# A change to a kernel

A Trainium2 kernel in raw Bass. Each change is traced through the code before it is run; then its result is given, and at the end why.

## The inputs

From the reference program:

~~~python
D_MODEL = 1024
BATCH = 1
SEQ = 512
DEPTH = 2
CTX_LEN = 256
GRID_W = 64
N_POOL_GROUPS = 4
POOL_GROUP = 128
POOL_WIDTH = N_POOL_GROUPS * POOL_GROUP
POOL_WINDOWS = (2, 4, 8, 16)
GLA_HEADS = 4
GLA_DK = 64
GLA_DV = 128
GLA_KW = GLA_HEADS * GLA_DK
GLA_VW = GLA_HEADS * GLA_DV
GATE_RANK = 16
GATE_TAU = 16.0
CHUNK = 64
D_FF = 2816
N_MOD = 9
EPS = 1e-6
OFF_K = 0
OFF_V = OFF_K + GLA_KW
OFF_AF = OFF_V + GLA_VW
OFF_AB = OFF_AF + GATE_RANK
OFF_Q = OFF_AB + GATE_RANK
OFF_R = OFF_Q + GLA_KW
OFF_POOL = OFF_R + GLA_VW
OFF_GP = OFF_POOL + POOL_WIDTH
OFF_GG = OFF_GP + D_MODEL
IN_COLS = OFF_GG + D_MODEL
kernel_name = "hybrid_pool_gla_macaron_dit"
_drawn_inputs = setup_inputs
def setup_inputs(seed: int = 0) -> dict:
    key = jax.random.key(seed)
    ks = jax.random.split(key, 24)
    f32 = jnp.float32
    L = DEPTH
    def nrm(k, shape, fan):
        return jax.random.normal(k, shape, f32) * (fan ** -0.5)
    def near_one(k, shape):
        return 1.0 + 0.02 * jax.random.normal(k, shape, f32)
    def small(k, shape, s):
        return s * jax.random.normal(k, shape, f32)
    return {
        "x": jax.random.normal(ks[0], (BATCH, SEQ, D_MODEL), f32),
        "c": jax.random.normal(ks[1], (BATCH, D_MODEL), f32),
        "ctx": jax.random.normal(ks[2], (BATCH, CTX_LEN, D_MODEL), f32),
        "c_ctx": jax.random.normal(ks[3], (D_MODEL,), f32),
        "w_mod": nrm(ks[4], (L, D_MODEL, N_MOD * D_MODEL), D_MODEL),
        "b_mod": small(ks[5], (L, N_MOD * D_MODEL), 0.02),
        "norm_w": near_one(ks[6], (L, 3, D_MODEL)),
        "ffn1_up": nrm(ks[7], (L, D_MODEL, 2 * D_FF), D_MODEL),
        "ffn1_down": nrm(ks[8], (L, D_FF, D_MODEL), D_FF),
        "w_in": nrm(ks[9], (L, D_MODEL, IN_COLS), D_MODEL),
        "w_af_up": nrm(ks[10], (L, GATE_RANK, GLA_KW), GATE_RANK),
        "b_af": small(ks[11], (L, GLA_KW), 0.1),
        "w_ab_up": nrm(ks[12], (L, GATE_RANK, GLA_KW), GATE_RANK),
        "b_ab": small(ks[13], (L, GLA_KW), 0.1),
        "gla_norm_w": near_one(ks[14], (L, GLA_DV)),
        "pool_w": nrm(ks[15], (L, N_POOL_GROUPS, POOL_GROUP, POOL_GROUP), POOL_GROUP),
        "pool_scale": near_one(ks[16], (L, POOL_WIDTH)),
        "w_br_pool": nrm(ks[17], (L, POOL_WIDTH, D_MODEL), POOL_WIDTH),
        "w_br_gla": nrm(ks[18], (L, GLA_VW, D_MODEL), GLA_VW),
        "w_out": nrm(ks[19], (L, D_MODEL, D_MODEL), D_MODEL),
        "ffn2_up": nrm(ks[20], (L, D_MODEL, 2 * D_FF), D_MODEL),
        "ffn2_down": nrm(ks[21], (L, D_FF, D_MODEL), D_FF),
        "final_norm_w": near_one(ks[22], (D_MODEL,)),
    }
def setup_inputs(seed=0):
    import zlib
    import numpy as np
    out = dict(_drawn_inputs(seed))
    spreads = {}
    factors = {'b_af': 3.124, 'b_ab': 3.597, 'gla_norm_w': 8.0, 'pool_scale': 6.014, 'final_norm_w': 2.82}
    for name, (base, spread) in spreads.items():
        noise = np.random.default_rng([zlib.crc32(name.encode()), seed]).standard_normal(out[name].shape)
        drawn = base * np.exp(spread * noise) if base else spread * noise
        out[name] = __import__('jax').numpy.asarray(drawn.astype(out[name].dtype))
    for name, factor in factors.items():
        out[name] = (out[name] * factor).astype(out[name].dtype)
    return out
~~~

## The kernel

This version passes the check below. Parts that the changes do not touch are left out, as marked.

~~~python
from contextlib import ExitStack
import numpy as np
import concourse.bass as bass
from concourse import mybir
P = 128
D = 1024
SEQ = 512
CTX = 256
NT = SEQ + CTX
DEPTH = 2
GRID_W = 64
GRID_H = SEQ // GRID_W
# ... lines 13 to 33 left out
DC = D // P
# ... lines 35 to 38 left out
MODJ = MODC // 2
START_JOBS = 2 * DC // 2
THIRDS = ((0, 8), (8, 8), (16, 6))
SQ_ADDED = DC - 2
# ... lines 43 to 59 left out
BOTH = ((0, SEQ), (SEQ, CTX))
LATENT = ((0, SEQ),)
# ... lines 62 to 85 stand in the diff
        for ffn in range(2):
            first = layer == 0 and ffn == 0
# ... lines 88 to 94 stand in the diff
                if s == len(slots) - 1:
# ... lines 96 to 103 left out
    two = lambda what, off, i: [(what, off + (2 * i + s) * P, P, 2 * i + s) for s in range(2)]
# ... lines 105 to 112 left out
def parts_of(kind, layer, what=None):
    if layer == DEPTH - 1 and (kind in ("gates", "out") or what in ("q", "r", "u")):
        return LATENT
    return BOTH
def phase_parts(ph):
    return ph["parts"]
def build(nc, t):
    plan = make_plan()
    ctx = ExitStack()
    def sem(name):
        return ctx.enter_context(nc.semaphore(name))
# ... lines 124 to 126 left out
    wraw = sb("wraw", [P, 4, DC, P])
    whi = sb("whi", [P, 2, DC, P], F32R)
    wlo = sb("wlo", [P, 2, DC, P], F32R)
# ... lines 130 to 134 left out
    gate = sb("gate", [P, 2 * DC])
# ... lines 136 to 138 left out
    rstd = sb("rstd", [P, NT])
    tok = sb("tok", [P, HEADS * NBLK])
    class Layout:
        def __init__(self):
            self.stack, self.n = ExitStack(), 0
        def __call__(self, name, shape, dt=F32):
            return self.stack.enter_context(nc.sbuf_tensor(name, shape, dt))
        def skip(self, kib, name):
            return self(name, [P, kib * 256])
        def done(self):
            self.stack.close()
    lay = Layout()
    hhi = lay("hhi", [P, DC * NT], F32R)
    hlo = lay("hlo", [P, DC * NT], F32R)
    mhi = lay("mhi", [P, DC * NT], F32R)
    mlo = lay("mlo", [P, DC * NT], F32R)
# ... lines 155 to 159 left out
    lay = Layout()
# ... lines 161 to 166 left out
    lay = Layout()
    lay.skip(96, "pad_ffn")
    ssq = lay("ssq", [P, NT])
    sq = lay("sq", [P, 2, NT])
# ... lines 171 to 173 left out
    modraw = lay("modraw", [P, 2, DC, 2 * P])
# ... lines 175 to 180 stand in the diff
    rsil = lay("rsil", [P, 4, NT])
# ... lines 182 to 194 left out
    lay = Layout()
# ... lines 196 to 205 left out
    lay = Layout()
# ... lines 207 to 209 left out
    lay = Layout()
# ... lines 211 to 213 left out
    lay = Layout()
# ... lines 215 to 217 left out
    ps = ctx.enter_context(nc.psum_tensor("ps", [P, 8 * 512], F32))
    def bank(b, c0=0, n=512):
        return ps[:, 512 * b + c0:512 * b + c0 + n]
    def pair_ps(b, s, part, rows=P):
        t0, n = part
        c = 512 * (3 * b + s) if t0 == 0 else 512 * (3 * b + 2) + CTX * s
        return ps[0:rows, c:c + n]
    w_loaded = [sem(f"w_loaded{i}") for i in range(4)]
    hi_split = sem("hi_split")
    lo_split = sem("lo_split")
    w_used = sem("w_used")
    pair_free = sem("pair_free")
# ... lines 230 to 236 left out
    set_up = sem("set_up")
# ... lines 238 to 247 left out
    mod_sum = sem("mod_sum")
# ... lines 249 to 254 stand in the diff
    bc_ready = sem("bc_ready")
    ht_ready = sem("ht_ready")
# ... lines 257 to 295 left out
    def repeat(eng, start, end, first, body):
# ... lines 297 to 301 left out
        elif end > start:
# ... lines 303 to 310 stand in the diff
    def at_least(eng, s, value):
        if not isinstance(value, int) or value > 0:
            eng.wait_ge(s, value)
# ... lines 314 to 319 left out
    class Steps:
        def __init__(self, eng, s):
            self.eng, self.s, self.n = eng, s, 0
        def link(self, ins):
            self.n += 1
            ins.then_inc(self.s, 1)
# ... lines 326 to 344 stand in the diff
    def m_base_merge(l):
        return m_base(l, 1) - DC
    def h_base(a):
        return 2 * DC * a - DC * max(0, a - (4 * DEPTH - 2)) + DC * max(0, a - (4 * DEPTH - 1))
    def follows_norm(ph):
        return ph["kind"] in ("proj", "gates") or (ph["kind"] == "up" and ph["third"] == 0)
    def second_unit(ph):
        unit = ph["unit"] + 1
        return unit, unit % 4, unit % 2
# ... lines 354 to 358 left out
        unit, misc = u0, MISC * l
        for n, units in enumerate(proj_pairs()):
# ... lines 361 to 367 left out
                outs = [(pt, pair_ps(pair % 2, s, pt)) for pt in parts_of("proj", l, what)]
# ... lines 369 to 475 left out
    def w_load_count(unit, slot4):
        return 4 * unit + (16 - 4 * slot4)
    def proj_scalar(act, steps, l, u0, p0, split_hi):
        unit, misc = u0, MISC * l
        for n, units in enumerate(proj_pairs()):
# ... lines 481 to 575 left out
        unit, misc = u0, MISC * l
        for n, units in enumerate(proj_pairs()):
# ... lines 578 to 702 left out
        buf = gates_phase(l)["pair"] % 2
# ... lines 704 to 718 left out
    with ctx:
        block = ctx.enter_context(nc.Block())
# ... lines 721 to 727 stand in the diff
                    sp.wait_ge(mod_step, DC * 2 * (job - START_JOBS - 1))
                sp.dma_start(modraw[:, buf], wm[layer][:, :, ds((job - layer * MODJ) * 2 * P, 2 * P)]
                             ).then_inc(mod_loaded[buf], 16)
            def load_unit(unit, slot, src, k, cols=P):
                at_least(sp, lo_split, unit - 3)
                sp.dma_start(wraw[:, slot, 0:k, 0:cols], src).then_inc(w_loaded[slot], 16)
# ... lines 734 to 745 left out
            for ph in plan:
# ... lines 747 to 771 left out
                for a, b, jobs in segments(ph):
                    def body(i, jobs=jobs):
                        nxt = sp.snap((i + 1) * P) if kind == "gates" else 0
                        for h in range(2):
                            for s in range(2):
# ... lines 777 to 784 left out
                                elif h == 0:
                                    src, k = w_in[:, :, ds(OFF_GP + s * D - P + nxt, P)], DC
                                else:
# ... lines 788 to 795 stand in the diff
            sp.wait_ge(stored, 16 * XBLK)
# ... lines 797 to 811 stand in the diff
                pe.wait_ge(lo_split, unit + 2)
                for n_pt, pt in enumerate(parts):
# ... lines 814 to 817 left out
                    for k, s in order:
# ... lines 819 to 821 left out
                        for w, a in ((whi, hhi), (whi, hlo), (wlo, hhi)):
                            o = pair_ps(buf, s, LATENT[0])[:, t0:t0 + n] if halves else pair_ps(buf, s, pt)
                            opens, closes = (t0 == 0, t0 > 0) if halves else (t0 == 0 or s == 0, t0 == 0 or s == 1)
                            mm = nc.tensor.matmul(
# ... lines 826 to 828 left out
                                skip_group_check=True)
# ... lines 830 to 849 stand in the diff
                for pt in parts:
# ... lines 851 to 858 stand in the diff
                    for h in range(2):
# ... lines 860 to 880 left out
            pe.wait_ge(cond_ready, 1)
# ... lines 882 to 888 stand in the diff
                    mm.then_inc(bc_ready, 1)
# ... lines 890 to 898 left out
            transpose_first_mod(START_JOBS // 2 - 1)
# ... lines 900 to 914 stand in the diff
                parts = phase_parts(ph)
# ... lines 916 to 921 left out
                for a, b, jobs in segments(ph):
                    def body(i, jobs=jobs):
                        for h in range(2):
                            pair, buf = p0 + 2 * i + h, (p0 + h) % 2
                            at_least(pe, pair_free, pair - 1)
                            if is_split_ahead(ph, i, h, 1):
# ... lines 928 to 932 left out
                                first_pair(u0, buf, norm_parts(ph), h_base(4 * l + (2 if kind == "gates" else 3 * ph["ffn"])),
                                           between, second_half(n_ph))
# ... lines 935 to 946 stand in the diff
                                if kind == "up":
                                    mm = unit_products(unit, slot, DC, hhi, hlo, outs, None)
                                elif kind == "down":
                                    wait = (m_ready, m_before + 1) if first else None
# ... lines 951 to 960 left out
                                mm.then_inc(w_used, 1)
                            if jobs:
                                mod_sums(j0 + 2 * i + h, (j0 + h) % 2)
# ... lines 964 to 971 stand in the diff
                at_least(pe, out_row, j - 1)
# ... lines 973 to 975 left out
# ... lines 976 to 985 stand in the diff
                nc.scalar.activation(sq[:, (j if isinstance(j, int) else 0) % 2, 0:c], x[:, ds(j * NT, c)],
                                     ACT.Square).then_inc(sq_ready, 1)
            def root(n, parts):
                act.wait_ge(var_ready, n + 1)
                b, nb = parts[0][0] // P, sum(pt[1] for pt in parts) // P
                nc.scalar.activation(tok[:, b:b + nb], bank(7, 256 + b, nb), ACT.Sqrt, bias=eps[:, 0:1],
                                     scale=1.0 / D).then_inc(std_ready, 1)
            def hi_chunk(i, a, l, which, parts, tmp):
# ... lines 994 to 996 left out
                sh = cond_of(parts[c]) * DEPTH * MODC + l * MODC + 3 * which * DC + j
# ... lines 998 to 1004 stand in the diff
# ... lines 1005 to 1023 left out
            for n_ph, ph in enumerate(plan):
# ... lines 1025 to 1033 left out
                for a, b, jobs in segments(ph):
                    def body(i, jobs=jobs):
                        for h in range(2):
                            pair, buf = p0 + 2 * i + h, (p0 + h) % 2
                            unit = u0 + 4 * i + 2 * h
                            for s in range(1, 3):
# ... lines 1040 to 1051 stand in the diff
                                    ins = nc.scalar.activation(stmp[:, h, pt[0]:pt[0] + pt[1]], pair_ps(buf, 0, pt), ACT.Silu)
                                ins.then_inc(silu_done, 1)
                                act.wait_ge(pair_free, pair + 1)
# ... lines 1055 to 1066 left out
                            elif kind == "gates":
                                act.wait_ge(merge_ready, DC * l + i + 1)
                                col = act.snap((i + 1) * NT)
                                nc.scalar.activation(mhi[:, ds(col - NT, c)], mf[:, 1, ds(col - NT, c)],
                                                     ACT.Copy).then_inc(mhi_done, 1)
# ... lines 1072 to 1091 stand in the diff
                act.wait_ge(out_t, j + 1)
                nc.scalar.activation(orow[:, :, j * P:(j + 1) * P], bank(j % 2).rearrange("p (b n) -> p b n", b=XBLK),
                                     ACT.Copy).then_inc(out_row, 1)
        @block.vector
        def _(dve):
            steps = Steps(dve, dve_step)
            def split_lo(unit, slot4, slot2):
                dve.wait_ge(hi_split, unit + 1)
                nc.vector.tensor_tensor(wlo[:, slot2], wraw[:, slot4], whi[:, slot2].bitcast(F32),
                                        ALU.subtract).then_inc(lo_split, 1)
            def mod_accumulate(job, buf, ks):
# ... lines 1103 to 1105 left out
                for k in ks:
                    for c in range(2):
# ... lines 1108 to 1110 left out
                        else:
                            dve.wait_ge(mod_step, 2 * DC * (job - START_JOBS) + 2 * k - 1 + c)
                            ins = nc.vector.scalar_tensor_tensor(
# ... lines 1114 to 1124 left out
            def reciprocals(n, parts):
                dve.wait_ge(std_ready, n + 1)
                b, nb = parts[0][0] // P, sum(pt[1] for pt in parts) // P
                nc.vector.reciprocal(tok[:, b:b + nb], tok[:, b:b + nb]).then_inc(rec_ready, 1)
# ... lines 1129 to 1145 left out
            def amplitudes(l, which):
                dve.wait_ge(mod_done, mod_needed(l, 3 * which + 2))
                for e in range(2):
                    sc = e * DEPTH * MODC + l * MODC + (3 * which + 1) * DC
                    steps.link(nc.vector.scalar_tensor_tensor(
                        out=amul[:, e * DC:(e + 1) * DC], in0=modv[:, sc:sc + DC], scalar=1.0,
                        in1=vecs[:, l, ROW_NORM + which * DC:ROW_NORM + (which + 1) * DC],
                        op0=ALU.add, op1=ALU.mult))
# ... lines 1154 to 1172 left out
            def norm_step(i, a, l, which, parts, tmp, factor):
                if i < DC * len(parts):
                    scaled(i, a, parts, tmp, factor)
                if i:
                    rest(i - 1, a, l, which, parts, tmp)
# ... lines 1178 to 1186 stand in the diff
            for l in range(DEPTH):
# ... lines 1188 to 1198 left out
            for n_ph, ph in enumerate(plan):
# ... lines 1200 to 1202 left out
                if kind == "proj":
                    proj_vector(dve, steps, l, u0, p0, split_lo)
                    gla_vector(dve, steps, l, u0, lambda i: norm_step(
                        i, 4 * l + 2, l, 1, parts_of("gates", l),
# ... lines 1207 to 1213 stand in the diff
                        g0 = e * DEPTH * MODC + l * MODC + w * DC
# ... lines 1215 to 1218 left out
                for a, b, jobs in segments(ph):
                    def body(i, jobs=jobs):
                        for h in range(2):
                            pair, buf = p0 + 2 * i + h, (p0 + h) % 2
# ... lines 1223 to 1231 stand in the diff
                                split_lo(unit + 2, (u0 + 2 * h + 2) % 4, u0 % 2)
                            if jobs:
                                mod_accumulate(job, (j0 + h) % 2, range(DC // 2, DC))
                            if kind == "up":
                                dve.wait_ge(silu_done, s0 + 2 * i + h + 1)
                                at_least(dve, m_ready, m0 + 2 * i + h - 1)
                                for pt in parts:
                                    ins = nc.vector.tensor_tensor(mtmp[:, h, pt[0]:pt[0] + pt[1]], pair_ps(buf, 1, pt),
# ... lines 1240 to 1245 left out
                            elif kind in ("down", "out"):
                                dve.wait_ge(w_used, unit + 2)
                                for s in range(2):
                                    n = 4 * i + 2 * h + s
                                    for t0, m in parts:
                                        e = cond_of((t0, m))
                                        ins = nc.vector.scalar_tensor_tensor(
                                            out=x[:, ds(n * NT + t0, m)], in0=pair_ps(buf, s, (t0, m)),
# ... lines 1254 to 1266 stand in the diff
                                dve.wait_ge(w_used, unit + 2)
                                dve.wait_ge(pair_free, pair)
                                for s in range(2):
                                    for t0, m in parts:
                                        v = mf[:, s, ds(i * NT + t0, m)]
                                        ins = nc.vector.tensor_tensor(v, pair_ps(buf, s, (t0, m)), v, ALU.mult)
# ... lines 1273 to 1277 left out
                                nc.vector.tensor_tensor(mlo[:, ds(i * NT, c)], mf[:, 1, ds(i * NT, c)],
                                                        mhi[:, ds(i * NT, c)].bitcast(F32),
                                                        ALU.subtract).then_inc(m_ready, 1)
# ... lines 1281 to 1299 stand in the diff
                at_least(dve, out_t, j - 1)
                nc.vector.scalar_tensor_tensor(out=htmp[:, j % 2, 0:SEQ], in0=x[:, j * NT:j * NT + SEQ],
                                               scalar=vecs[:, 1, ROW_X1 + j:ROW_X1 + j + 1], in1=ps[:, 3072:3072 + SEQ],
                                               op0=ALU.mult, op1=ALU.mult).then_inc(ht_ready, 1)
# ... lines 1304 to 1314 stand in the diff
                    "p (r c) -> p r c", c=n + w)[:, :, a:b]
# ... lines 1316 to 1326 left out
            def pool_groups(l, p0):
                pool.wait_ge(s_mix, 16 * 5 * (l + 1))
                for g, w in enumerate(WINDOWS):
# ... lines 1330 to 1357 left out
                    ins = nc.gpsimd.tensor_tensor(tokens, free, tokens, ALU.subtract)
                    if l < DEPTH - 1:
# ... lines 1360 to 1368 left out
                            steps.link(nc.gpsimd.tensor_tensor(free[:, :, a:b], sums[:, :, a:b], rec, ALU.mult))
# ... lines 1370 to 1382 stand in the diff
                    pool_groups(l, p0)
# ... lines 1384 to 1393 left out
                    for h in range(HEADS):
                        pool.wait_ge(o_used, o_before(l, h // 2) + blocks(l))
                        nc.gpsimd.tensor_tensor(rsil[:, h, 0:c], bsum[:, h, 0:c], rsil[:, h, 0:c],
# ... lines 1397 to 1407 stand in the diff
def constants():
# ... lines 1409 to 1436 left out
~~~

## The check

Each version is built for the chip and then run in the instruction-level simulator with its race detector on. The run must end, and the outputs must be finite and agree with the reference within bounds. A version can fail by a data race, a semaphore race, a deadlock, NaN or inf, wrong values, a read of memory that it has not written, or a refusal by the build. The simulator fills memory that was never written with NaN and refuses most reads of bytes that still belong to an earlier tile.

## Change 1, to the kernel above

~~~diff
--- before.py
+++ after.py
@@ -62,24 +62,19 @@
 LATENT_HALVES = ((0, SEQ // 2), (SEQ // 2, SEQ // 2))
 def make_plan():
     plan, unit, pair, job = [], 0, 0, START_JOBS
-    def add(kind, layer, pairs, ffn=0, third=0, jobs=0, units=None, parts=BOTH, half=None):
+    def add(kind, layer, pairs, ffn=0, third=0, jobs=0, units=None, parts=BOTH, ahead=None):
         nonlocal unit, pair, job
         units = 2 * pairs if units is None else units
-        plan.append(dict(kind=kind, layer=layer, ffn=ffn, third=third, unit=unit, pair=pair, parts=parts, half=half,
+        plan.append(dict(kind=kind, layer=layer, ffn=ffn, third=third, unit=unit, pair=pair, parts=parts, ahead=ahead,
                          pairs=pairs, units=units, job=job if plan else job - 2, jobs=jobs))
         unit, pair, job = unit + units, pair + pairs, job + jobs
-    def add_halves(kind, layer, ffn, halves, **more):
-        for half, part in enumerate(halves):
-            add(kind, layer, DC // 2, ffn, parts=(part,), half=half, **more)
     def add_ffn(layer, ffn, jobs):
         end = layer == DEPTH - 1 and ffn == 1
         parts = LATENT if end else BOTH
         for t, (_, n) in enumerate(THIRDS):
             add("up", layer, n, ffn, t, jobs[2 * t], parts=parts)
-            if t < len(THIRDS) - 1 or end:
-                add("down", layer, DC // 2, ffn, t, jobs[2 * t + 1], parts=parts)
-            else:
-                add_halves("down", layer, ffn, BOTH, third=t)
+            add("down", layer, DC // 2, ffn, t, jobs[2 * t + 1], parts=parts,
+                ahead=BOTH if t == len(THIRDS) - 1 and not end else None)
     left = DEPTH * MODJ - START_JOBS
     slots = [n for _, k in THIRDS for n in (k, DC // 2)]
     for layer in range(DEPTH):
@@ -88,7 +83,8 @@
             if ffn == 1:
                 add("proj", layer, 9, units=17)
                 add("gates", layer, 2 * DC, parts=parts_of("gates", layer))
-                add_halves("out", layer, 0, parts_of("out", layer) if layer < DEPTH - 1 else LATENT_HALVES)
+                add("out", layer, DC // 2, parts=parts_of("out", layer),
+                    ahead=BOTH if layer < DEPTH - 1 else LATENT_HALVES)
             jobs = []
             for s, n in enumerate(slots):
                 room = n if not first else n - 2 if s == 0 else n
@@ -175,6 +171,11 @@
     macc = lay("macc", [P, 2, 2, 2 * P])
     lay.done()
     lay = Layout()
+    lay.skip(123, "pad_more")
+    whi_more = lay("whi_more", [P, 2, DC, P], F32R)
+    wlo_more = lay("wlo_more", [P, 2, DC, P], F32R)
+    lay.done()
+    lay = Layout()
     lay.skip(48, "pad_proj")
     kq = lay("kq", [P, 4, NT])
     vt = lay("vt", [P, NBLK, VW])
@@ -249,6 +250,8 @@
     mod_done = sem("mod_done")
     sq_ready = sem("sq_ready")
     sq_used = sem("sq_used")
+    ahead_done = sem("ahead_done")
+    ahead_x = sem("ahead_x")
     var_ready = sem("var_ready")
     std_ready = sem("std_ready")
     rec_ready = sem("rec_ready")
@@ -303,8 +306,10 @@
             with eng.Fori(start, end) as i:
                 body(i)
     def segments(ph):
-        if ph is plan[-1] or ph["half"] == 1:
+        if ph is plan[-1]:
             return [(a, a + 1, False) for a in range(ph["pairs"] // 2)]
+        if ph["ahead"]:
+            return [(0, 1, False)]
         j0 = 1 if ph is plan[0] else 0
         j = j0 + ph["jobs"] // 2
         return [(a, b, w) for a, b, w in ((0, j0, False), (j0, j, True), (j, ph["pairs"] // 2, False)) if a < b]
@@ -326,19 +331,29 @@
             self.eng.wait_ge(self.s, self.n)
     def last_norm_out(ph):
         return (ph["kind"] == "down" and ph["third"] == 2) or ph["kind"] == "out"
-    for n_, ph_ in enumerate([p for p in plan if last_norm_out(p)]):
-        ph_["norm"] = n_ + 1
+    norm, sq_count, used_count, split = 1, DC, SQ_ADDED, 0
+    for ph_ in plan:
+        if last_norm_out(ph_):
+            ph_.update(norm=norm, sq=sq_count, used=used_count, split=split)
+            two = ph_["ahead"] is not None
+            norm, split = norm + 1 + two, split + two
+            sq_count, used_count = sq_count + (DC + DC // 2 if two else DC), used_count + (DC if two else SQ_ADDED)
     LAST_NORM = plan[-1]["norm"]
     def cond_of(part):
         return int(part[0] >= SEQ)
     def part_blocks(part):
         return range(part[0] // P, (part[0] + part[1]) // P)
-    def followed(ph):
-        n_ph = plan.index(ph)
-        nxt = plan[n_ph + 2 - ph["half"]]
+    def following(ph):
+        nxt = plan[plan.index(ph) + 1]
         return nxt, {"proj": 1}.get(nxt["kind"], 2 * nxt["ffn"])
     def norm_parts(nxt):
-        return LATENT_HALVES if nxt["layer"] == DEPTH - 1 and nxt["ffn"] == 1 and nxt["kind"] == "up" else phase_parts(nxt)
+        before = plan[plan.index(nxt) - 1] if nxt is not plan[0] else nxt
+        return before["ahead"] or phase_parts(nxt)
+    def tail_slots(ph, s):
+        unit = ph["unit"] + DC // 2 + s
+        return (whi, wlo, unit % 2) if s < 2 else (whi_more, wlo_more, s - 2)
+    def jobs_before(ph):
+        return min(ph["job"] + ph["jobs"], DEPTH * MODJ)
     def m_base(l, ffn, third=0):
         hidden = sum(n for _, n in THIRDS)
         return hidden * (2 * l + ffn) + DC * (l + ffn) + sum(n for _, n in THIRDS[:third])
@@ -721,7 +736,8 @@
         @block.sync
         def _(sp):
             wm = [t["w_mod"][l].rearrange("(c p) n -> p c n", p=P) for l in range(DEPTH)]
-            def load_mod(job, layer, buf):
+            def load_mod(job, layer, buf, unit):
+                at_least(sp, w_used, unit)
                 if isinstance(job, int) and job < START_JOBS + 2:
                     sp.wait_ge(mod_done, START_JOBS)
                 else:
@@ -788,8 +804,15 @@
                                     src, k = (w_pool, w_gla)[s][:, :, ds(nxt - P, P)], 4
                                 load_unit(unit, slot, src, k)
                             if jobs:
-                                load_mod(j0 + 2 * i + h, (j0 >= MODJ) * 1, (j0 + h) % 2)
+                                load_mod(j0 + 2 * i + h, (j0 >= MODJ) * 1, (j0 + h) % 2, u0)
                     repeat(sp, a, b, ph is plan[0] and a < 2, body)
+                for s in range(DC // 2 if ph["ahead"] else 0):
+                    unit = u0 + DC // 2 + s
+                    if kind == "down":
+                        src, k = down[:, f0:f0 + fk, (DC // 2 + s) * P:(DC // 2 + s + 1) * P], fk
+                    else:
+                        src, k = w_out[:, :, (DC // 2 + s) * P:(DC // 2 + s + 1) * P], DC
+                    load_unit(unit, unit % 4, src, k)
             sp.wait_ge(out_row, DC)
             for b in range(XBLK):
                 sp.dma_start(t["out"][0, b * P:(b + 1) * P, :], orow[:, b, :]).then_inc(stored, 16)
@@ -797,15 +820,19 @@
         @block.tensor
         def _(pe):
             def unit_products(unit, slot, kk, hi, lo, outs, chunk_wait):
-                pe.wait_ge(lo_split, unit + 1)
+                pe.wait_ge(hi_split, unit + 1)
                 for k in range(kk):
                     if chunk_wait is not None:
                         pe.wait_ge(chunk_wait[0], chunk_wait[1] + k)
-                    for w, a in ((whi, hi), (whi, lo), (wlo, hi)):
+                    for a in (hi, lo):
                         for (t0, n), o in outs:
-                            last = k == kk - 1 and w is wlo
-                            mm = nc.tensor.matmul(o, w[:, slot, k, :], a[:, k * NT + t0:k * NT + t0 + n],
-                                                  start=(k == 0 and w is whi and a is hi), stop=last)
+                            nc.tensor.matmul(o, whi[:, slot, k, :], a[:, k * NT + t0:k * NT + t0 + n],
+                                             start=(k == 0 and a is hi), stop=False)
+                pe.wait_ge(lo_split, unit + 1)
+                for k in range(kk):
+                    for (t0, n), o in outs:
+                        mm = nc.tensor.matmul(o, wlo[:, slot, k, :], hi[:, k * NT + t0:k * NT + t0 + n],
+                                              start=False, stop=k == kk - 1)
                 return mm
             def first_pair(unit, buf, parts, base, between=lambda n_pt: None, inside=lambda n_pt, k: None):
                 halves = parts is LATENT_HALVES
@@ -830,20 +857,20 @@
                         if n_pt == len(parts) - 1 and k == DC - 1:
                             mm.then_inc(w_used, 1)
                     between(n_pt)
-            def norm_sum(n, parts):
-                if n == 0:
-                    pe.wait_ge(set_up, 1)
+            def norm_sum(parts, used, squares):
                 blocks_in = [b for pt in parts for b in part_blocks(pt)]
-                pe.wait_ge(sq_used, SQ_ADDED * (n + 1))
+                pe.wait_ge(sq_used, used)
                 for j in range(SQ_ADDED - 1, DC):
                     if j >= SQ_ADDED:
-                        pe.wait_ge(sq_ready, DC * n + j + 1)
+                        pe.wait_ge(sq_ready, squares - DC + j + 1)
                     for b in blocks_in:
                         src = (ssq if j < SQ_ADDED else sq[:, j % 2])[:, b * P:(b + 1) * P]
                         mm = nc.tensor.matmul(bank(7, 256 + b, 1), src, ones[:, 0:1],
                                               start=(j < SQ_ADDED and b == blocks_in[0]),
                                               stop=(j == DC - 1 and b == blocks_in[-1]), skip_group_check=True)
                 mm.then_inc(var_ready, 1)
+            def norm_sum_ahead(ph, half):
+                norm_sum((ph["ahead"][half],), ph["used"] + SQ_ADDED + 2 * half, ph["sq"] + DC + half * DC // 2)
             def norm_spread(n, parts, jobs):
                 pe.wait_ge(mod_done, jobs)
                 pe.wait_ge(rec_ready, n + 1)
@@ -851,8 +878,6 @@
                     for b in part_blocks(pt):
                         mm = nc.tensor.transpose(bank(6, b * P, P), tok[:, b:b + 1].to_broadcast([P, P]), ident[:])
                 mm.then_inc(bc_ready, 1)
-            def jobs_before(ph):
-                return min(ph["job"] + ph["jobs"], DEPTH * MODJ)
             def mod_sums(job, buf):
                 pe.wait_ge(mod_step, DC * 2 * (job + 1 - START_JOBS))
                 for c in range(2):
@@ -882,7 +907,8 @@
             both = cond[:].rearrange("p (c k) -> p k c", c=2)
             for j in range(START_JOBS):
                 if j == START_JOBS // 2:
-                    norm_sum(0, BOTH)
+                    pe.wait_ge(set_up, 1)
+                    norm_sum(BOTH, SQ_ADDED, DC)
                     pe.wait_ge(rec_ready, 1)
                     for b in range(NBLK):
                         mm = nc.tensor.transpose(bank(6, b * P, P), tok[:, b:b + 1].to_broadcast([P, P]), ident[:])
@@ -900,15 +926,46 @@
             pe.wait_ge(xt_used, DC)
             def second_half(n_ph):
                 def inside(n_pt, k):
-                    if n_ph and plan[n_ph - 1]["half"] == 1:
-                        before = plan[n_ph - 1]
+                    before = plan[n_ph - 1]
+                    if n_ph and before["ahead"]:
                         if (n_pt, k) == (0, 2):
-                            norm_sum(before["norm"], before["parts"])
-                        if (n_pt, k) == (0, DC - 1):
-                            a = 4 * plan[n_ph]["layer"] + (1 if plan[n_ph]["kind"] == "proj" else 3 * plan[n_ph]["ffn"])
-                            pe.wait_ge(ht_ready, h_base(a) + DC)
-                            norm_spread(before["norm"], before["parts"], jobs_before(before))
+                            norm_sum_ahead(before, 1)
+                        if (n_pt, k) == (0, 4 if before["ahead"] is BOTH else DC - 1):
+                            if before["ahead"] is LATENT_HALVES:
+                                a = 4 * plan[n_ph]["layer"] + 3 * plan[n_ph]["ffn"]
+                                pe.wait_ge(ht_ready, h_base(a) + DC)
+                            norm_spread(before["norm"] + 1, before["ahead"][1:], jobs_before(before))
                 return inside
+            def products_ahead(ph, s, part, kk):
+                unit, p = ph["unit"] + DC // 2 + s, ph["pair"] + 2 + s // 2
+                hi, lo, slot = tail_slots(ph, s)
+                t0, n = part
+                o = bank(3 * (p % 2) + s % 2, 0, n)
+                first = part is ph["ahead"][0]
+                if first:
+                    at_least(pe, pair_free, p - 1)
+                    pe.wait_ge(hi_split, unit + 1)
+                else:
+                    pe.wait_ge(ahead_x, 6 * ph["split"] + s + 1)
+                for k in range(kk):
+                    for a in (mhi, mlo):
+                        nc.tensor.matmul(o, hi[:, slot, k, :], a[:, k * NT + t0:k * NT + t0 + n],
+                                         start=(k == 0 and a is mhi), stop=False)
+                if first:
+                    pe.wait_ge(lo_split, unit + 1)
+                for k in range(kk):
+                    mm = nc.tensor.matmul(o, lo[:, slot, k, :], mhi[:, k * NT + t0:k * NT + t0 + n],
+                                          start=False, stop=k == kk - 1)
+                mm.then_inc(ahead_done if first else w_used, 1)
+            def tail(ph, kk):
+                for s in range(DC // 2):
+                    products_ahead(ph, s, ph["ahead"][0], kk)
+                products_ahead(ph, 0, ph["ahead"][1], kk)
+                norm_sum_ahead(ph, 0)
+                products_ahead(ph, 1, ph["ahead"][1], kk)
+                norm_spread(ph["norm"], ph["ahead"][:1], jobs_before(ph))
+                products_ahead(ph, 2, ph["ahead"][1], kk)
+                products_ahead(ph, 3, ph["ahead"][1], kk)
             for n_ph, ph in enumerate(plan):
                 l, kind, u0, p0, j0 = ph["layer"], ph["kind"], ph["unit"], ph["pair"], ph["job"]
                 fk = THIRDS[ph["third"]][1]
@@ -935,12 +992,6 @@
                             for s in range(2):
                                 if is_split_ahead(ph, i, h, 1):
                                     continue
-                                if ph["half"] == 1 and 2 * i + h == 1:
-                                    first = plan[n_ph - 1]
-                                    if s == 0:
-                                        norm_sum(first["norm"], first["parts"])
-                                    else:
-                                        norm_spread(first["norm"], first["parts"], jobs_before(first))
                                 unit, slot = u0 + 4 * i + 2 * h + s, (u0 + s) % 2
                                 outs = [(pt, pair_ps(buf, s, pt)) for pt in parts]
                                 first = h == 0 and s == 0
@@ -964,8 +1015,10 @@
                             if kind == "gates" and h == 0 and isinstance(i, int) and i == 0:
                                 pe.wait_ge(oy_ready, 4 * l + 3)
                     repeat(pe, a, b, peeled(ph, a), body)
+                if ph["ahead"]:
+                    tail(ph, fk if kind == "down" else DC)
                 if ph is plan[-1]:
-                    norm_sum(LAST_NORM, LATENT)
+                    norm_sum(LATENT, ph["used"] + SQ_ADDED, ph["sq"] + DC)
                     norm_spread(LAST_NORM, LATENT, DEPTH * MODJ)
             for j in range(DC):
                 pe.wait_ge(ht_ready, h_base(4 * DEPTH) + j + 1)
@@ -976,10 +1029,53 @@
         @block.scalar
         def _(act):
             steps = Steps(act, act_step)
-            def split_hi(unit, slot4, slot2):
+            def split_hi(unit, slot4, slot2, used=None):
                 act.wait_ge(w_loaded[slot4], w_load_count(unit, slot4))
-                at_least(act, w_used, unit - 1)
+                at_least(act, w_used, unit - 1 if used is None else used)
                 nc.scalar.activation(whi[:, slot2], wraw[:, slot4], ACT.Copy).then_inc(hi_split, 1)
+            def split_hi_ahead(ph, s):
+                unit = ph["unit"] + DC // 2 + s
+                hi, _, slot = tail_slots(ph, s)
+                act.wait_ge(w_loaded[unit % 4], w_load_count(unit, unit % 4))
+                if s < 2:
+                    act.wait_ge(w_used, unit - 1)
+                else:
+                    act.wait_ge(w_used, ph["unit"])
+                    act.wait_ge(mod_done, jobs_before(ph))
+                nc.scalar.activation(hi[:, slot], wraw[:, unit % 4], ACT.Copy).then_inc(hi_split, 1)
+            def square_ahead(ph, s, half):
+                t0, c = ph["ahead"][half]
+                j = DC // 2 + s
+                if half and s % 2:
+                    act.wait_ge(pair_free, ph["pair"] + 3 + s // 2)
+                else:
+                    act.wait_ge(ahead_x, 6 * ph["split"] + half * DC // 2 + s // (1 + half) + 1)
+                act.wait_ge(sq_used, ph["used"] + (j - 1 if s < 2 or half == 0 else j + 1))
+                nc.scalar.activation(sq[:, s % 2, t0:t0 + c], x[:, j * NT + t0:j * NT + t0 + c],
+                                     ACT.Square).then_inc(sq_ready, 1)
+            def tail(ph):
+                for s in range(1, DC // 2):
+                    split_hi_ahead(ph, s)
+                    if s > 1:
+                        square_ahead(ph, s - 2, 0)
+                square_ahead(ph, 2, 0)
+                square_ahead(ph, 3, 0)
+                nxt = plan[plan.index(ph) + 1]
+                unit = nxt["unit"]
+                split_hi(unit, unit % 4, unit % 2, ph["unit"] + DC // 2 + 1)
+                root(ph["norm"], ph["ahead"][:1])
+                square_ahead(ph, 0, 1)
+                square_ahead(ph, 1, 1)
+                split_hi(*second_unit(nxt), ph["unit"] + DC // 2 + 2)
+                norm_chunk(ph, 0)
+                norm_chunk(ph, 1)
+                square_ahead(ph, 2, 1)
+                norm_chunk(ph, 2)
+                square_ahead(ph, 3, 1)
+                norm_chunk(ph, 3)
+                root(ph["norm"] + 1, ph["ahead"][1:])
+                for i in range(4, 2 * DC):
+                    norm_chunk(ph, i)
             def squares(n, j, parts):
                 at_least(act, sq_used, SQ_ADDED * n + j - 1)
                 c = sum(pt[1] for pt in parts)
@@ -998,7 +1094,7 @@
                 nc.scalar.activation(hhi[:, j * NT + t0:j * NT + t0 + m], tmp(i)[:, t0:t0 + m],
                                      ACT.Identity, bias=modv[:, sh:sh + 1]).then_inc(hhi_ready, 1)
             def norm_chunk(ph, i):
-                nxt, which = followed(ph)
+                nxt, which = following(ph)
                 hi_chunk(i, 4 * nxt["layer"] + (0, 1, 3)[which], nxt["layer"], which, norm_parts(nxt),
                          lambda j: htmp[:, j % 2])
             act.dma_start(ident[:], t["const_ident"]).then_inc(s_const, 16)
@@ -1040,12 +1136,6 @@
                                 if not (isinstance(i, int) and ph is plan[-1] and 2 * i + h == ph["pairs"] - 1 and s == 2) \
                                         and not is_split_ahead(ph, i, h, s):
                                     split_hi(unit + s, (u0 + 2 * h + s) % 4, (u0 + s) % 2)
-                                if ph["half"] == 1:
-                                    first = plan[n_ph - 1]
-                                    if 2 * i + h == 1 and s == 2:
-                                        root(first["norm"], first["parts"])
-                                    if 2 * i + h >= 2 and s == 2:
-                                        norm_chunk(ph, 2 * i + h - 2)
                             if kind == "up":
                                 act.wait_ge(w_used, unit + 2)
                                 for pt in parts:
@@ -1072,20 +1162,14 @@
                             elif last_norm_out(ph):
                                 t0 = parts[0][0]
                                 for s in range(2):
-                                    k = SQ_ADDED * ph["norm"] + 4 * i + 2 * h + s
+                                    k = ph["used"] + 4 * i + 2 * h + s
                                     act.wait_ge(pair_free, pair + 1)
                                     act.wait_ge(sq_used, k - 1)
                                     nc.scalar.activation(sq[:, s, t0:t0 + c], x[:, ds((4 * i + 2 * h + s) * NT + t0, c)],
                                                          ACT.Square).then_inc(sq_ready, 1)
                     repeat(act, a, b, peeled(ph, a), body)
-                if ph["half"] == 1:
-                    split_hi(*second_unit(plan[n_ph + 1]))
-                    for i in range(2, DC):
-                        norm_chunk(ph, i)
-                        if i == DC - 3:
-                            root(ph["norm"], ph["parts"])
-                    for i in range(DC, 2 * DC):
-                        norm_chunk(ph, i)
+                if ph["ahead"]:
+                    tail(ph)
                 elif ph is plan[-1]:
                     root(LAST_NORM, LATENT)
             for j in range(DC):
@@ -1178,9 +1262,59 @@
             def two_rows(j):
                 return htmp[:, j % 2]
             def norm_chunk(ph, i):
-                nxt, which = followed(ph)
+                nxt, which = following(ph)
                 norm_step(i, 4 * nxt["layer"] + (0, 1, 3)[which], nxt["layer"], which, norm_parts(nxt), two_rows,
                           ps[:, 3072:3072 + NT])
+            def split_lo_ahead(ph, s):
+                unit = ph["unit"] + DC // 2 + s
+                hi, lo, slot = tail_slots(ph, s)
+                dve.wait_ge(hi_split, unit + 1)
+                nc.vector.tensor_tensor(lo[:, slot], wraw[:, unit % 4], hi[:, slot].bitcast(F32),
+                                        ALU.subtract).then_inc(lo_split, 1)
+            def update_ahead(ph, s, half):
+                part = t0, m = ph["ahead"][half]
+                n, p = DC // 2 + s, ph["pair"] + 2 + s // 2
+                if half:
+                    dve.wait_ge(w_used, ph["unit"] + n + 1)
+                else:
+                    dve.wait_ge(ahead_done, DC // 2 * ph["split"] + s + 1)
+                e = cond_of(part)
+                nc.vector.scalar_tensor_tensor(
+                    out=x[:, n * NT + t0:n * NT + t0 + m], in0=bank(3 * (p % 2) + s % 2, 0, m),
+                    scalar=gate[:, e * DC + n:e * DC + n + 1], in1=x[:, n * NT + t0:n * NT + t0 + m],
+                    op0=ALU.mult, op1=ALU.add).then_inc(pair_free if half and s % 2 else ahead_x, 1)
+            def tail(ph):
+                nxt, which = following(ph)
+                split_lo_ahead(ph, 1)
+                split_lo_ahead(ph, 2)
+                update_ahead(ph, 0, 0)
+                split_lo_ahead(ph, 3)
+                for s in range(1, DC // 2):
+                    update_ahead(ph, s, 0)
+                amplitudes(nxt["layer"], which)
+                split_lo(nxt["unit"], nxt["unit"] % 4, nxt["unit"] % 2)
+                update_ahead(ph, 0, 1)
+                reciprocals(ph["norm"], ph["ahead"][:1])
+                update_ahead(ph, 1, 1)
+                dve.wait_ge(bc_ready, ph["norm"] + 1)
+                norm_chunk(ph, 0)
+                split_lo(*second_unit(nxt))
+                norm_chunk(ph, 1)
+                norm_chunk(ph, 2)
+                update_ahead(ph, 2, 1)
+                norm_chunk(ph, 3)
+                update_ahead(ph, 3, 1)
+                norm_chunk(ph, 4)
+                norm_chunk(ph, 5)
+                reciprocals(ph["norm"] + 1, ph["ahead"][1:])
+                norm_chunk(ph, 6)
+                norm_chunk(ph, 7)
+                dve.wait_ge(bc_ready, ph["norm"] + 2)
+                for i in range(DC, 2 * DC):
+                    norm_chunk(ph, i)
+                if which == 1:
+                    nc.vector.tensor_copy(rstd[:], ps[:, 3072:3072 + NT])
+                norm_chunk(ph, 2 * DC)
             dve.memset(ones[:], 1.0)
             dve.memset(eps[:], EPS).then_inc(set_up, 1)
             dve.wait_ge(vec_t, 1)
@@ -1207,7 +1341,7 @@
                         lambda j: mf[:, 0, (j % 2) * NT:(j % 2 + 1) * NT], rstd),
                         lambda: split_lo(*second_unit(gates_phase(l))))
                     continue
-                if (kind == "down" and ph["third"] == 0) or (kind == "out" and ph["half"] == 0):
+                if (kind == "down" and ph["third"] == 0) or kind == "out":
                     w = {"out": 5}.get(kind, 2 + 6 * ph["ffn"])
                     dve.wait_ge(mod_done, mod_needed(l, w + 1))
                     for e in range(2):
@@ -1223,9 +1357,6 @@
                             unit, job = u0 + 4 * i + 2 * h, j0 + 2 * i + h
                             if not is_split_ahead(ph, i, h, 1):
                                 split_lo(unit + 1, (u0 + 2 * h + 1) % 4, (u0 + 1) % 2)
-                            if ph["half"] == 1 and 2 * i + h == 1:
-                                first = plan[n_ph - 1]
-                                reciprocals(first["norm"], first["parts"])
                             if jobs:
                                 mod_accumulate(job, (j0 + h) % 2, range(DC // 2))
                             if not (isinstance(i, int) and ph is plan[-1] and 2 * i + h == ph["pairs"] - 1):
@@ -1254,13 +1385,6 @@
                                             scalar=gate[:, ds(e * DC + n, 1)], in1=x[:, ds(n * NT + t0, m)],
                                             op0=ALU.mult, op1=ALU.add)
                                 ins.then_inc(pair_free, 1)
-                                if ph["half"] == 1 and 2 * i + h == 1:
-                                    nxt, which = followed(ph)
-                                    amplitudes(nxt["layer"], which)
-                                    dve.wait_ge(bc_ready, plan[n_ph - 1]["norm"] + 1)
-                                    norm_chunk(ph, 0)
-                                if ph["half"] == 1 and 2 * i + h > 1:
-                                    norm_chunk(ph, 2 * i + h - 1)
                             elif h == 0:
                                 pass
                             else:
@@ -1281,19 +1405,8 @@
                             if jobs:
                                 mod_finish(job, (j0 >= MODJ) * 1)
                     repeat(dve, a, b, peeled(ph, a), body)
-                if ph["half"] == 1:
-                    nxt, which = followed(ph)
-                    split_lo(*second_unit(nxt))
-                    for i in range(3, DC):
-                        norm_chunk(ph, i)
-                        if i == DC - 2:
-                            reciprocals(ph["norm"], ph["parts"])
-                    dve.wait_ge(bc_ready, ph["norm"] + 1)
-                    for i in range(DC, 2 * DC):
-                        norm_chunk(ph, i)
-                    if which == 1:
-                        nc.vector.tensor_copy(rstd[:], ps[:, 3072:3072 + NT])
-                    norm_chunk(ph, 2 * DC)
+                if ph["ahead"]:
+                    tail(ph)
             reciprocals(LAST_NORM, LATENT)
             dve.wait_ge(bc_ready, LAST_NORM + 1)
             for j in range(DC):
@@ -1304,11 +1417,11 @@
         @block.gpsimd
         def _(pool):
             steps = Steps(pool, pool_step)
-            def add_squares(n, j, buf, parts):
+            def add_squares(j, parts, squares, used):
                 t0, c = parts[0][0], sum(pt[1] for pt in parts)
-                pool.wait_ge(sq_ready, DC * n + j + 1)
-                at_least(pool, sq_used, SQ_ADDED * n + j)
-                nc.gpsimd.tensor_tensor(ssq[:, t0:t0 + c], ssq[:, t0:t0 + c], sq[:, buf, t0:t0 + c],
+                pool.wait_ge(sq_ready, squares)
+                at_least(pool, sq_used, used - 1)
+                nc.gpsimd.tensor_tensor(ssq[:, t0:t0 + c], ssq[:, t0:t0 + c], sq[:, j % 2, t0:t0 + c],
                                         ALU.add).then_inc(sq_used, 1)
             def windows(n, w, rows):
                 view = lambda i, a, b: padded[i][:, 0:rows * (n + w)].rearrange(
@@ -1370,13 +1483,12 @@
                         ins = nc.gpsimd.tensor_tensor(src[:, None, SEQ:NT], free, src[:, None, SEQ:NT], ALU.subtract)
                     ins.then_inc(pooled, 1)
                     pool.wait_ge(pooled, 4 * l + g + 1)
-            def clear_squares(n, parts):
-                at_least(pool, var_ready, n - (1 if parts[0][0] else 0))
-                t0, c = parts[0][0], sum(pt[1] for pt in parts)
-                steps.link(nc.gpsimd.memset(ssq[:, t0:t0 + c], 0.0))
-            clear_squares(0, BOTH)
+            def clear_squares(n):
+                at_least(pool, var_ready, n)
+                steps.link(nc.gpsimd.memset(ssq[:], 0.0))
+            clear_squares(0)
             for j in range(SQ_ADDED):
-                add_squares(0, j, j % 2, BOTH)
+                add_squares(j, BOTH, j + 1, j + 1)
             for ph in plan:
                 l, kind, u0, p0 = ph["layer"], ph["kind"], ph["unit"], ph["pair"]
                 if kind == "proj":
@@ -1397,11 +1509,14 @@
                                                 ALU.mult).then_inc(oscaled, 1)
                         pool.wait_ge(oscaled, 4 * l + h + 1)
                 elif last_norm_out(ph):
-                    n = ph["norm"]
                     pool.wait_ge(w_used, u0 + 2)
-                    clear_squares(n, phase_parts(ph))
-                    for j in range(SQ_ADDED):
-                        add_squares(n, j, j % 2, phase_parts(ph))
+                    clear_squares(ph["norm"])
+                    for j in range(DC // 2 if ph["ahead"] else SQ_ADDED):
+                        add_squares(j, phase_parts(ph), ph["sq"] + j + 1, ph["used"] + j + 1)
+                    for half in range(2 if ph["ahead"] else 0):
+                        for s in range(2):
+                            add_squares(DC // 2 + s, (ph["ahead"][half],), ph["sq"] + DC // 2 * (1 + half) + s + 1,
+                                        ph["used"] + DC // 2 + 2 * half + s + 1)
 _INS = ["x", "c", "ctx", "c_ctx", "w_mod", "b_mod", "norm_w", "ffn1_up", "ffn1_down", "w_in", "w_af_up", "b_af",
         "w_ab_up", "b_ab", "gla_norm_w", "pool_w", "pool_scale", "w_br_pool", "w_br_gla", "w_out",
         "ffn2_up", "ffn2_down", "final_norm_w"]
~~~

### Trace

**Step 1. The hunks in order.**
- Plan: the two-part "down"/"out" phases become one phase with `ahead=BOTH` or `LATENT_HALVES`.
- SBUF: `whi_more`, `wlo_more` are overlaid at 123 KiB.
- Semaphores: `ahead_done` and `ahead_x` are added.
- `segments`: an ahead phase runs one trip, (0,1).
- Counters `norm`, `sq`, `used`, `split`; helpers `following`, `norm_parts`, `tail_slots`, `jobs_before`.
- SP: `load_mod` waits for `w_used`; four tail loads are added.
- PE: `unit_products` runs all whi products, then wlo; `norm_sum` takes counts; `products_ahead` and `tail` are new; the second spread moves to k=4 for BOTH.
- ACT: `split_hi_ahead`, `square_ahead`, `tail`. DVE: `split_lo_ahead`, `update_ahead`, `tail`. Pool: `add_squares` by explicit counts, and a full clear of `ssq`.

**Step 2. Units and weight slots.** For an ahead phase with base u0, the body trip handles units u0..u0+3. Its last `s == 2` split makes u0+4 in whi slot u0%2. The tail's s=1 splits u0+5 after `w_used` ≥ u0+4, so u0+3, the last holder of that slot, is finished. s=2 and s=3 go to `whi_more` slots 0 and 1. The next phase's u0+8 takes the slot of u0+4, with `used` = u0+5; u0+9 takes the slot of u0+5, with u0+6. In the tail `w_used` rises only on the second part, after its lo products, so neither slot is overwritten early. `hi_split` order is 4,5,6,7,8,9 and `lo_split` follows the same order.

**Step 3. wraw.** `load_unit` waits `lo_split` ≥ unit−3. For u0+7 that is u0+4, given by u0+3's split. For u0+8 it is u0+5, given by u0+4's. `w_load_count` with unit 4q+slot gives 16(q+1). Both agree.

**Step 4. Does the 16 KiB overlay collide?** `modraw` is 2·8·256·4 = 16 KiB and the new pair is 16 KiB. The lines that fix modraw's offset are left out. The waits show that the overlap is intended: ACT waits `mod_done` ≥ `jobs_before(ph)` before filling `whi_more`, and DVE fills `wlo_more` after `hi_split`. In the other direction, `at_least(sp, w_used, unit)` with u0 of a later phase requires every tail product to be complete. Reuse by a later tail is covered by `act.wait_ge(w_used, ph["unit"])`. Projection buffers filled by ACT/DVE come after later products; any DMA into that area is in left-out lines.

**Step 5. Could the new SP wait deadlock?** In a trip the two units of h are loaded before `load_mod`. The previous phase's tail needs only u0 and u0+1 of this phase, and both are issued before SP stops. After an ordinary phase only u0 is needed. The wait is reachable.

**Step 6. PSUM banks of the tail.** `bank(3 * (p % 2) + s % 2, 0, n)`: s=0,1 use pair p0+2 and wait `pair_free` ≥ p0+1; s=2,3 use p0+3 and wait p0+2. Those free the same-parity body pairs. The second part reuses the bank after `ahead_x` ≥ 6·split+s+1. DVE increments are four for the first part and two (s=0,2) for the second, so 6 per phase; s=1,3 give `pair_free` p0+3 and p0+4. The next first pair, p0+4, waits p0+3, after update (1,1), which follows (0,1) in the strict FIFO that the Trainium skill's TensorE page gives for VectorE.

**Step 7. Square counts.** Initially sq=8, used=6. An ahead phase makes 4+4+4=12 squares and 4+2+2=8 adds, matching the increments of 12 and 8. Pool waits sq+5,+6 and sq+9,+10. PE waits sq+7,+8, then sq+11,+12, and `used`+6, then +8. ACT overwrites: first part s=2 waits used+5 and s=3 used+6; second part s=0,1 wait used+3,+4 for other columns than the first part's; s=2 waits used+7 and s=3 used+8. Each names the add that read that buffer. The last phase gets used+6 and sq+8.

**Step 8. Banks 6 and 7.** With BOTH, the first spread fills bank 6. PE's second sum and second spread write bank 7 at columns 256+b and 0..255, while DVE chunks 0..7 read bank 6 only, so dropping the `ht_ready` wait there is harmless. The Trainium skill's PSUM page makes concurrent use of one bank by two engines an error, which matters with LATENT_HALVES, where both spreads are in bank 6. That case keeps `pe.wait_ge(ht_ready, h_base(a) + DC)`, with a=7 giving 104+8. ACT's root reads bank 7 before `rec_ready`, and PE spreads after it.

**Step 9. Tail order, run by hand.**
- PE makes four first-part products, (0,1), sum, (1,1), spread, (2,1), (3,1).
- DVE does (0,1), reciprocals, (1,1), then waits `bc_ready`. PE reaches the spread needing only those reciprocals.
- ACT's `square_ahead(ph, 2, 1)` needs `ahead_x` 6·split+6, from DVE after chunk 2; chunk 2 needs ACT's chunk 1, already issued.
- ACT's square (3,1) needs `pair_free` p0+4, after DVE chunk 3, which needs ACT's chunk 2, also earlier.
- PE's sum at k=2 needs those squares and h chunks up to 2. ACT's second root follows it, and DVE's reciprocals come after chunk 5, which needs ACT's chunk 4 but nothing from PE at k=4. PE's wait there is met. No cycle appears.

**Step 10. Does the earlier start in `unit_products` expose anything?** whi is written before `hi_split`, and DVE only reads it meanwhile. `start` is still the first product of each output and the chunk waits precede the first reads of hi and lo. The wlo pass reads hi chunks already waited for. Outputs that share the context bank are opened in the same order as before.

**Step 11. x, gate, tok, names.** Second-part updates touch other columns than the first-part squares read. Norm reads of x follow `bc_ready`, which depends on squares that waited for the updates. Gate is filled at the start of "out"/"down third 0". `part is ph["ahead"][0]` and `parts is LATENT_HALVES` keep identity, since the same tuples are passed. `clear_squares` waits for `var_ready` ≥ norm, so all earlier sums have read `ssq`. The new SP tail uses `f0`, `fk` and `down`, whose assignments are left out.

**Step 12. Weighing.** No fault was found in the printed lines. The riskiest new access is `whi_more`/`wlo_more` over the modulation staging area; it is closed by `mod_done` on ACT and by `at_least(sp, w_used, unit)` on SP. The residual risk is in unseen DMA loads into that area. The forecast is that the version passes.

Verdict before the run: it passes the check (chance of passing: 77 in 100).

### Result

The version passed the check. It also gave the right result on a Trainium2 chip.

## Why change 1 passed

A near version failed with a data race:

~~~text
PsumBankConflict: PSUM bank conflict (core 0): DVE READ(ps) and the earlier PE WRITE(ps) both use PSUM bank 2, partitions 0-31, and nothing orders them: the earlier instruction is PE instruction #3398 and engine DVE is only synchronized with PE instructions through #3380.
Prior Instruction I-3840 :  PE Matmult out=[dt.float32@ps_set+1280:[[4096, 128], [1, 256]]] in=[dt.float32r@mlo_set+2048:[[6144, 128], [1, 256]], dt.float32r@whi_set+1280:[[2048, 128], [1, 128]]] start_tensor_calc=False stop_tensor_calc=False tile_size=(128, 128) tile_position=(0, 0) 
[cut]
~~~

From that version to this one:

~~~diff
--- before.py
+++ after.py
@@ -941,19 +941,20 @@
                 hi, lo, slot = tail_slots(ph, s)
                 t0, n = part
-                o = pair_ps(p % 2, s % 2, part)
+                o = bank(3 * (p % 2) + s % 2, 0, n)
                 first = part is ph["ahead"][0]
-                opens = first or s % 2 == 0
                 if first:
                     at_least(pe, pair_free, p - 1)
                     pe.wait_ge(hi_split, unit + 1)
+                else:
+                    pe.wait_ge(ahead_x, 6 * ph["split"] + s + 1)
                 for k in range(kk):
                     for a in (mhi, mlo):
                         nc.tensor.matmul(o, hi[:, slot, k, :], a[:, k * NT + t0:k * NT + t0 + n],
-                                         start=(k == 0 and a is mhi and opens), stop=False, skip_group_check=True)
+                                         start=(k == 0 and a is mhi), stop=False)
                 if first:
                     pe.wait_ge(lo_split, unit + 1)
                 for k in range(kk):
                     mm = nc.tensor.matmul(o, lo[:, slot, k, :], mhi[:, k * NT + t0:k * NT + t0 + n],
-                                          start=False, stop=(k == kk - 1 and (first or s % 2 == 1)), skip_group_check=True)
+                                          start=False, stop=k == kk - 1)
                 mm.then_inc(ahead_done if first else w_used, 1)
             def tail(ph, kk):
@@ -1280,5 +1281,5 @@
                 e = cond_of(part)
                 nc.vector.scalar_tensor_tensor(
-                    out=x[:, n * NT + t0:n * NT + t0 + m], in0=pair_ps(p % 2, s % 2, part),
+                    out=x[:, n * NT + t0:n * NT + t0 + m], in0=bank(3 * (p % 2) + s % 2, 0, m),
                     scalar=gate[:, e * DC + n:e * DC + n + 1], in1=x[:, n * NT + t0:n * NT + t0 + m],
                     op0=ALU.mult, op1=ALU.add).then_inc(pair_free if half and s % 2 else ahead_x, 1)
~~~

The easiest place to break is the second-part product in `products_ahead`. The rule comes from the message and from the Trainium skill's PSUM page: two engines may not use one bank and quadrant without an order, even at disjoint columns.

The near version used `pair_ps(p % 2, s % 2, part)`. For the context part this puts s=0 and s=1 of a pair in one bank, at columns 0 and 256. The message's write is at 1280 = 2·512+256, so it is an odd-s product in bank 2, from `mlo` and `whi`, hence s=1. DVE is ordered only through PE #3380, while the write is #3398. The read is therefore likely the s=0 update, released by `w_used` while the next product runs.

Here `bank(3 * (p % 2) + s % 2, 0, n)` gives each s of a pair its own bank, in both the product and the update. That bank was used by the same s's first part, so `pe.wait_ge(ahead_x, 6 * ph["split"] + s + 1)` holds the overwrite until update (s,0) has read it; all four first-part updates precede any second-part update on DVE. For the next pair in those banks, the `pair_free` counts close reuse.

The trace in hindsight. The forecast was right. Step 6 decided it: the counts p0+1, p0+2, six per phase and 6·split+s+1 recount correctly. It did not say that two units in one bank would collide, and step 12 ranked the overlay as riskiest instead.

Step 9 is false at "needing only those reciprocals": `norm_spread` also has `pe.wait_ge(mod_done, jobs)`. ACT waits for the same count before its s=2 split, so no cycle follows.

Steps 4, 5, 9 and 11 rested partly on left-out lines: modraw's offset, the loads, the norm chunk waits and `f0`, `fk`. The pass settles those doubts for this version, and the right result on the chip supports it there.

To carry over. When products and their PSUM reads are interleaved unit by unit, check that the next unit's product lands in another bank than the one being read, and that reuse of each bank waits for its previous reader.
